# A change to a kernel

A Trainium2 kernel in raw Bass. Each change is traced through the code before it is run; then its result is given, and at the end why.

## The inputs

From the reference program:

~~~python
D_MODEL = 1024
BATCH = 1
SEQ = 1024
DEPTH = 2
DEC_BATCH = 8
DEC_SEQ = 16
PAST_LEN = 512
CHUNK = 64
N_MIXERS = 2
N_A = (DEPTH + 1) // 2
N_B = DEPTH // 2
A_HEADS = 16
A_KV_HEADS = 4
A_HEAD_DIM = D_MODEL // A_HEADS
A_GROUP = A_HEADS // A_KV_HEADS
IDX_HEADS = 8
IDX_DIM = 64
TOPK_MAX = 256
Q_BLOCK = 128
A_SPLITS = [A_HEADS * A_HEAD_DIM, A_KV_HEADS * A_HEAD_DIM, A_KV_HEADS * A_HEAD_DIM,
            IDX_HEADS * IDX_DIM, IDX_DIM, IDX_HEADS]
A_IN = sum(A_SPLITS)
GLA_HEADS = 4
GLA_DK = D_MODEL // 2 // GLA_HEADS
GLA_DV = D_MODEL // GLA_HEADS
GLA_RANK = 16
GLA_TAU = 16.0
GLA_CHUNK = 64
B_SPLITS = [GLA_HEADS * GLA_DK, GLA_HEADS * GLA_DK, GLA_HEADS * GLA_DV, D_MODEL, GLA_RANK]
B_IN = sum(B_SPLITS)
D_FF = 4 * D_MODEL
EPS = 1e-6
kernel_name = 'dsa_gla_streaming_encoder_step'
_drawn_inputs = setup_inputs
def setup_inputs(seed: int = 0) -> dict:
    key = jax.random.key(seed)
    ks = jax.random.split(key, 20)
    f32 = jnp.float32
    nrm = lambda k, shp, s: jax.random.normal(k, shp, f32) * s
    return {
        'x_prompt': nrm(ks[0], (BATCH, SEQ, D_MODEL), 1.0),
        'x_sample': nrm(ks[1], (DEC_BATCH, DEC_SEQ, D_MODEL), 1.0),
        'cache_k': nrm(ks[2], (N_A, DEC_BATCH, PAST_LEN, A_KV_HEADS, A_HEAD_DIM), 1.0),
        'cache_v': nrm(ks[3], (N_A, DEC_BATCH, PAST_LEN, A_KV_HEADS, A_HEAD_DIM), 1.0),
        'cache_kidx': nrm(ks[4], (N_A, DEC_BATCH, PAST_LEN, IDX_DIM), 1.0),
        'state_gla': nrm(ks[5], (N_B, DEC_BATCH, GLA_HEADS, GLA_DK, GLA_DV), 1.0),
        'norm_mix': 1.0 + nrm(ks[6], (DEPTH, D_MODEL), 0.01),
        'norm_ffn': 1.0 + nrm(ks[7], (DEPTH, D_MODEL), 0.01),
        'norm_final': 1.0 + nrm(ks[8], (D_MODEL,), 0.01),
        'a_w_in': nrm(ks[9], (N_A, D_MODEL, A_IN), D_MODEL ** -0.5),
        'a_w_o': nrm(ks[10], (N_A, A_HEADS * A_HEAD_DIM, D_MODEL), (A_HEADS * A_HEAD_DIM) ** -0.5),
        'b_w_in': nrm(ks[11], (N_B, D_MODEL, B_IN), D_MODEL ** -0.5),
        'b_w_a2': nrm(ks[12], (N_B, GLA_RANK, GLA_HEADS * GLA_DK), GLA_RANK ** -0.5),
        'b_b_a': nrm(ks[13], (N_B, GLA_HEADS * GLA_DK), 0.1),
        'b_norm': 1.0 + nrm(ks[14], (N_B, GLA_DV), 0.01),
        'b_w_o': nrm(ks[15], (N_B, GLA_HEADS * GLA_DV, D_MODEL), (GLA_HEADS * GLA_DV) ** -0.5),
        'ffn_w_up': nrm(ks[16], (DEPTH, D_MODEL, D_FF), D_MODEL ** -0.5),
        'ffn_w_down': nrm(ks[17], (DEPTH, D_FF, D_MODEL), D_FF ** -0.5),
    }
def setup_inputs(seed=0):
    import zlib
    import numpy as np
    out = dict(_drawn_inputs(seed))
    spreads = {}
    factors = {}
    for name, (base, spread) in spreads.items():
        noise = np.random.default_rng([zlib.crc32(name.encode()), seed]).standard_normal(out[name].shape)
        drawn = base * np.exp(spread * noise) if base else spread * noise
        out[name] = __import__('jax').numpy.asarray(drawn.astype(out[name].dtype))
    for name, factor in factors.items():
        out[name] = (out[name] * factor).astype(out[name].dtype)
    return out
~~~

## The kernel

This version passes the check below. Parts that the changes do not touch are left out, as marked.

~~~python
from contextlib import ExitStack
import numpy as np
import concourse.bass as bass
from concourse import mybir
F32 = mybir.dt.float32
F32R = mybir.dt.float32r
U32 = mybir.dt.uint32
BF16 = mybir.dt.bfloat16
F16 = mybir.dt.float16
ACT = mybir.ActivationFunctionType
ALU = mybir.AluOpType
AX = mybir.AxisListType
P = 128
D = 1024
KB = D // P
SEQ, DEC_B, DEC_T, PAST = 1024, 8, 16, 512
NT_P = SEQ // P
NT = NT_P + 1
TOK = NT * P
# ... lines 20 to 27 left out
GH, DK, DV, RANK = 4, 128, 256, 16
TAU = 16.0
B_IN = 2 * GH * DK + GH * DV + D + RANK
# ... lines 31 to 40 left out
class Block:
# ... lines 42 to 51 left out
    def sb(self, name, shape, dt=F32):
        return self.ctx.enter_context(self.nc.sbuf_tensor(f"{self.name}_{name}", shape, dt))
    def ps(self, name, shape, dt=F32):
        return self.ctx.enter_context(self.nc.psum_tensor(f"{self.name}_{name}", shape, dt))
    def sem(self, name):
        self.sems.append(self.nc.alloc_semaphore(f"{self.name}_{name}"))
        return self.sems[-1]
# ... lines 59 to 63 left out
class Shared:
    def __init__(self, nc, ctx, name, ident, weights=True, raw0=None):
        def sb(what, shape, dt=F32):
            return ctx.enter_context(nc.sbuf_tensor(f"{name}_{what}", shape, dt))
        self.ident, self.sb = ident, sb
# ... lines 69 to 76 left out
        sb = self.sb
        self.raw = TwoSlots(self.raw0, sb("w_raw1", [P, KB, CW])) if first_raw else sb("w_raw", [P, 2, KB, CW])
        self.whi, self.wlo = sb("w_hi", [P, 2, KB, CW], F32R), sb("w_lo", [P, 2, KB, CW], F32R)
class TokenStage:
    XS = 4
    def __init__(self, b, sh, tag="", src_dram=None, src_sb=None, ready=None, gamma=None, y=None, order=None, banks=None, there=()):
# ... lines 83 to 95 left out
        if self.normed:
# ... lines 97 to 99 left out
            self.mhalf = b.sb(tag + "mhalf", [P, 1])
# ... lines 101 to 109 left out
    def cols(self, t):
        return slice(self.order[t] * P, (self.order[t] + 1) * P)
# ... lines 112 to 141 left out
    def pool_consts(self, e):
        if self.normed:
            e.memset(self.mhalf[:, :], -0.5).then_inc(self.mhalf_ready, 1)
            e.wait_ge(self.mhalf_ready, 1)
    def pool_rstd(self, e, t):
        if self.normed:
            e.wait_ge(self.sumsq_ready, t + 1)
            e.tensor_scalar(self.ms[:, t:t + 1], self.ss[:, t:t + 1], 1.0 / D, EPS, ALU.mult, ALU.add)\
                .then_inc(self.ms_ready, 1)
            e.wait_ge(self.ms_ready, t + 1)
            e.tensor_tensor(self.rstd[:, t:t + 1], self.ms[:, t:t + 1], self.mhalf[:, :], ALU.pow)\
                .then_inc(self.rstd_ready, 1)
    def dve_norm(self, e, t):
        if self.normed:
# ... lines 156 to 164 left out
            e.scalar_tensor_tensor(self.u[:, t % 2, :], self.tile(t), self.rstd[:, t:t + 1], self.g[:, :],
                                   ALU.mult, ALU.mult).then_inc(self.u_ready, 1)
# ... lines 167 to 196 left out
class Gemm:
    NB = 4
    def __init__(self, b, sh, chunks, preset, slot0=0, h=None, residual=None, next_w=None, acc_ring=4, loaded=False, orders=None):
# ... lines 200 to 219 left out
        orders = orders or {}
        for ci, c in enumerate(chunks):
            M = c["w"].shape[1]
            if c["form"] == "T":
                us = [dict(c=ci, g=g, j=j, m=min(P, M - j), n=GW) for g in orders.get(ci, range(NG)) for j in range(0, M, P)]
            else:
                us = [dict(c=ci, g=t // GRP, t=t, m=P, n=M) for t in orders.get(ci, range(NT))]
# ... lines 227 to 232 left out
        self.of = [[u for u in units if u["c"] == ci] for ci in range(len(chunks))]
# ... lines 234 to 248 left out
    def first_part(self, r):
        return (slice(None), self.slot(0), slice(KB // 2 * r, KB // 2 * (r + 1)), slice(0, self.width(0)))
# ... lines 251 to 355 left out
    def dve_evacuate(self, dve, u):
# ... lines 357 to 359 left out
        if u["op"] == "resid":
            cols = self.h[:, u["t"], u["c"] * CW:u["c"] * CW + n]
            if self.residual is not None:
                dve.wait_ge(self.res_in[s], 16 * (i // self.NB + 1))
                dve.tensor_tensor(cols, src, self.res[:, s, 0:n], ALU.add).then_inc(self.unit_out, 1)
            else:
                dve.tensor_tensor(cols, src, cols, ALU.add).then_inc(self.unit_out, 1)
        elif u["op"] == "silu":
            dve.wait_ge(self.sig_done, u["sig_before"] + 1)
            dve.tensor_tensor(self.stage[0:m, s, 0:n], src, self.sig[0:m, s, 0:n], ALU.mult).then_inc(self.unit_out, 1)
        elif u["op"] == "copy":
            dve.tensor_copy(self.stage[0:m, s, 0:n], src).then_inc(self.unit_out, 1)
        else:
            dve.tensor_scalar(self.stage[0:m, s, 0:n], src, u["op"], None, ALU.mult).then_inc(self.unit_out, 1)
# ... lines 374 to 505 left out
def mlp_phase(nc, name, sh, h, w_up, w_down, next_gamma, next_w=None, y=None):
# ... lines 507 to 510 left out
    with Block(nc, name) as b:
# ... lines 512 to 534 left out
        with nc.Block() as block:
# ... lines 536 to 637 left out
            def _(dve):
                def body(i, first, last):
                    for u in range(UU):
                        g, j = u // FB, u % FB
                        dve.wait_ge(relu_done, i * UU + (u + 1))
                        dve.tensor_tensor(sq[:, u % 2, :], relu[:, u % 2, :], relu[:, u % 2, :], ALU.mult)\
# ... lines 644 to 649 left out
                    for v in range(DU):
# ... lines 651 to 653 left out
                        dve.tensor_tensor(cols, dn_acc[:, v % 3, :], cols, ALU.add).then_inc(added, 1)
# ... lines 655 to 676 left out
class Choice:
# ... lines 678 to 684 left out
    def dve_round(self, dve, t):
# ... lines 686 to 692 left out
        self.done[t] = self.done.get(t, 0) + 1
        if self.done[t] == ROUNDS:
            dve.wait_ge(self.replaced, self.rounds)
            dve.tensor_scalar(sc, sc, CUT, NEG, ALU.is_gt, ALU.mult).then_inc(self.bias_done, 1)
# ... lines 697 to 743 left out
class Found:
# ... lines 745 to 747 left out
        self.sums, self.rank, self.mark = b.sb("found_sums", [P, SEQ]), b.sb("found_rank", [P, SEQ], F16), b.sb("found_mark", [P, SEQ], BF16)
# ... lines 749 to 756 left out
    def dve_part(self, dve, i, part):
# ... lines 758 to 760 left out
        sums, rank, mark, at = self.sums[:, 0:L], self.rank[:, 0:L], self.mark[:, 0:L], y.bitcast(F32)
        self.wait(dve)
        if part == 0:
            self.step(dve.tensor_scalar(sums, sc, at, BIG, ALU.is_le, ALU.mult))
            self.wait(dve)
            self.step(dve.tensor_tensor_reduce(sums, sums, sc, 1.0, BIG, ALU.add, ALU.min, self.above[:, 0:1]))
        elif part == 1:
            self.step(dve.tensor_scalar(mark, sc, at, None, ALU.is_gt, ALU.add, accum_out=self.count[:, 0:1]))
# ... lines 769 to 772 left out
        elif part == 2:
            self.step(dve.tensor_scalar(mark, sc, at, None, ALU.is_gt, ALU.add, accum_out=self.count[:, 0:1]))
            self.wait(dve)
            self.step(dve.tensor_scalar(self.need[:, :], self.count[:, :], -1.0, float(TOPK_P), ALU.mult, ALU.add))
            self.step(dve.tensor_scalar(mark, sc, at, None, ALU.is_equal))
        elif part == 3:
            self.step(dve.tensor_tensor_scan(rank, mark, mark, 0.0, ALU.add, ALU.max))
            self.wait(dve)
            self.step(dve.scalar_tensor_tensor(rank, rank, self.need[:, 0:1], mark, ALU.is_gt, ALU.mult))
        else:
            self.step(dve.scalar_tensor_tensor(sc, sc, at, rank, ALU.is_lt, ALU.max))
            self.wait(dve)
            dve.tensor_scalar(sc, sc, NEG, None, ALU.mult).then_inc(self.bias_done, 1)
def project_and_score_phase(nc, name, sh, chunks, slot0, qiT, wt, ki_out, score, cache_ki, ki_new, same_frame, s_bias, found,
# ... lines 787 to 792 left out
    with Block(nc, name) as b:
# ... lines 794 to 803 left out
        qi_s = b.sb("qi_s", [ID, DEC_B, IH, DEC_T])
        ws_raw, ws = b.sb("ws_raw", [P, DEC_B]), b.sb("ws", [P, DEC_B])
# ... lines 806 to 808 left out
        sums = b.ps("sums", [P, 2, 512])
# ... lines 810 to 825 left out
        for x in range(DEC_B):
            steps.append([("s_turn", x + 1, 0)][:x + 1 < DEC_B] + [("s_dots", x, 0)])
# ... lines 828 to 840 left out
        def add_sums():
            took = 0.0
            while to_add:
                plan.append(("s_add", to_add.pop(0)[0], 0))
                took += 1.0
                if plan[-1][1] == DEC_B - 1:
                    plan.append(("s_score", 0, 0))
            return took
        def unit():
# ... lines 850 to 852 left out
            if steps:
                plan.extend(steps[0])
                to_add.extend([x[1], 0] for x in steps[0] if x[0] == "s_dots")
                took += sum(PE_COST.get(x[0], 0.0) for x in steps.pop(0))
# ... lines 857 to 910 left out
        with nc.Block() as block:
            @block.sync
            def _(sp):
# ... lines 914 to 954 left out
                def load_early_q(v):
# ... lines 956 to 958 left out
                    sp.wait_ge(summed, DEC_B)
# ... lines 960 to 967 left out
                for kind, t, ih in plan:
                    if kind == "s_turn" and t + CR < DEC_B:
# ... lines 970 to 972 left out
                    elif kind == "unit":
# ... lines 974 to 976 left out
                        for load in early_after.get(t["i"], ()):
# ... lines 978 to 1003 left out
            def _(pe):
# ... lines 1005 to 1018 left out
                for kind, t, ih in plan:
                    if kind == "unit":
                        gm.pe_unit(pe, t)
                    elif kind == "index":
# ... lines 1023 to 1027 left out
                        for j in range(k):
                            cols = slice(j * L // k, (j + 1) * L // k)
                            for x, keys in enumerate((ki_hi, ki_lo)):
                                mm = pe.matmul(dst[:, j, 0:L // k], q_split[:, NUMBER[t] % 2, ih, :], keys[:, cols],
# ... lines 1032 to 1052 left out
                    elif kind == "s_add":
# ... lines 1054 to 1057 left out
                        pe.matmul(sums[:, 0, 0:PAST], sel[:, t * P:(t + 1) * P], rl[:, m % RR, 0:PAST],
                                  start=(t == 0), stop=(t == DEC_B - 1))
                        pe.matmul(sums[:, 1, 0:DEC_T], sel[:, t * P:(t + 1) * P], rl[:, m % RR, PAST:L_S],
                                  start=(t == 0), stop=(t == DEC_B - 1)).then_inc(summed, 1)
# ... lines 1062 to 1115 left out
            def _(dve):
                se.dve_begin(dve)
                dve.wait_ge(w_loaded, 16)
                dve.tensor_scalar(w[:, :, :], w_raw[:, :, :], IH ** -0.5, None, ALU.mult).then_inc(w_done, 1)
                for r in range(2):
                    dve.wait_ge(ki_hi_done, r + 1)
                    cols = slice(r * 512, (r + 1) * 512)
# ... lines 1123 to 1126 left out
                for kind, t, x in plan:
                    if kind == "s_new":
                        dve.wait_ge(ws_in, 16 * (IH + 1))
                        dve.tensor_scalar(ws[:, :], ws_raw[:, :], IH ** -0.5, None, ALU.mult).then_inc(ws_done, 1)
                        dve.wait_ge(ws_done, 1)
                        dve.wait_ge(sel_zero, 1)
                        dve.tensor_tensor(sel[:, :].rearrange("p (s n) -> p s n", s=DEC_B)[:, :, 0:DEC_T],
                                          ident_of[:, :].unsqueeze(1).broadcast_to([P, DEC_B, DEC_T]),
                                          ws[:, :].unsqueeze(2).broadcast_to([P, DEC_B, DEC_T]), ALU.mult).then_inc(sel_done, 1)
                    elif kind == "s_score":
                        dve.wait_ge(summed, DEC_B)
                        dve.tensor_copy(s_score[:, 0:L_S], sums[:, :, :].rearrange("p j n -> p (j n)")[:, 0:L_S])\
                            .then_inc(s_score_out, 1)
                    elif kind == "s_round":
# ... lines 1141 to 1148 left out
                        if t == S_ROUNDS - 1:
                            dve.wait_ge(s_replaced, S_ROUNDS)
                            dve.tensor_scalar(s_bias[:, :], s_score[:, 0:L_S], CUT, NEG, ALU.is_gt, ALU.mult).then_inc(s_bias_done, 1)
                    elif kind == "index":
# ... lines 1153 to 1155 left out
                        if x == 0:
                            dve.tensor_scalar(sc, rl[:, rn % RR, 0:L], w[:, t, 0:1], None, ALU.mult).then_inc(scored, 1)
                        else:
                            dve.wait_ge(scored, n)
                            dve.scalar_tensor_tensor(sc, rl[:, rn % RR, 0:L], w[:, t, x:x + 1], sc, ALU.mult, ALU.add)\
# ... lines 1161 to 1173 left out
def attention_phase(nc, name, ident, qT, k_out, v_out, score, cache_k, cache_v, k_new, v_new, s_bias, o, found, begun,
                    pre_k, pre_nk, pre_q, spare_w, spare_x, next_w):
    SAMPLE, ORDER = NT_P, ATT_ORDER
    PROMPT = [t for t in ORDER if t != SAMPLE]
    GH4 = HEADS // KVH
    PAIRS, PB, L_S = KVH // 2, PAST // P, PAST + DEC_T
    assert DEC_B * PAIRS == HEADS
# ... lines 1181 to 1186 left out
    stream = lambda n: ((n - start_of[SAMPLE]) // PAIRS, n % PAIRS)
# ... lines 1188 to 1218 left out
    left = [t for t in CHOICE if t not in SEARCHED for _ in range(ROUNDS - begun.get(t, 0))]
# ... lines 1220 to 1230 left out
    with Block(nc, name) as b:
# ... lines 1232 to 1238 left out
        q_s, q_new = b.sb("q_streams", [P, PAIRS, DEC_B, P]), pre_q[:, 0:PAIRS * GH4 * P].rearrange("p (a g n) -> p a g n", a=PAIRS, g=GH4)
# ... lines 1240 to 1246 left out
        nv, ckT = b.sb("new_v", [DEC_T, DEC_B, KVH * HD]), b.sb("cached_kT", [P, 2, PAST])
        open_, none = b.sb("open", [P, T0, T0 * P]), b.sb("none", [P, L_S // 2])
        rows_of = b.sb("rows_of", [P, DEC_B, P], BF16)
# ... lines 1250 to 1261 left out
        ck_in, cv_in = ([b.sem(f"{what}_in{i}") for i in range(SR)] for what in ("ck", "cv"))
        q_hi_done, q_lo_done = b.sem("q_hi_done"), b.sem("q_lo_done")
        qs_done, k_doubled, k_lo_done, new_v_in = b.sem("qs_done"), b.sem("k_doubled"), b.sem("k_lo_done"), b.sem("new_v_in")
# ... lines 1265 to 1270 left out
        with nc.Block() as block:
            @block.sync
            def _(sp):
# ... lines 1274 to 1321 left out
                for i, t in enumerate(ORDER):
# ... lines 1323 to 1330 left out
                    rows = o[SEQ:TOK, :].rearrange("(s t) (a c) -> a t s c", t=DEC_T, a=PAIRS)
                    for r in range(2):
                        for g in range(GH4):
                            p0, c0 = r * HD + g * DEC_T, (r * GH4 + g) * HD
                            tile = ot[p0:p0 + DEC_T, i % 2, :].rearrange("p (s a d) -> p s a d", a=PAIRS, d=HD)
                            for a in range(PAIRS):
                                sp.dma_start(rows[a][:, :, c0:c0 + HD], tile[:, :, a, :]).then_inc(o_stored[i % 2], 16)
# ... lines 1338 to 1361 left out
            def _(pe):
# ... lines 1363 to 1377 left out
                def turn_keys(n):
                    (s, pair), i = stream(n), key_bank[n]
# ... lines 1380 to 1386 left out
                def logits(n):
# ... lines 1388 to 1390 left out
                    if t == SAMPLE:
                        s, pair = stream(n)
                        pe.wait_ge(turned_out, key_bank[n] + 1)
                        if n == 0:
                            pe.wait_ge(qs_done, 2 * PAIRS)
# ... lines 1396 to 1403 left out
                    else:
# ... lines 1405 to 1409 left out
                        for j in range(k):
                            cols = slice(j * L // k, (j + 1) * L // k)
                            for y, keys in enumerate((k_hi, k_lo)):
                                mm = pe.matmul(slot[:, n % 2, j, 0:L // k], q_split[:, x % 2, hd, :],
                                               keys[:, hd // GH4, cols], start=(y == 0), stop=(y == 1))
# ... lines 1415 to 1423 left out
                def stream_values(n):
# ... lines 1425 to 1428 left out
                    s, pair = stream(n)
# ... lines 1430 to 1437 left out
                def values(q, half):
# ... lines 1439 to 1457 left out
                for n in range(-1, N + 8):
# ... lines 1459 to 1468 left out
                    if n in VALUES_AT:
                        values(*VALUES_AT[n])
# ... lines 1471 to 1473 left out
            def _(act):
# ... lines 1475 to 1483 left out
                for pair in range(PAIRS):
                    act.activation(q_s[0:HD, pair, :, 0:HD].rearrange("p b (g t) -> p g b t", t=DEC_T),
                                   q_new[0:HD, pair, :, :].rearrange("p g (b t) -> p g b t", t=DEC_T), ACT.Copy)\
                        .then_inc(qs_done, 1)
# ... lines 1488 to 1498 left out
                def turn_out(n):
                    for x, i in enumerate(bank_of[n]):
# ... lines 1501 to 1509 left out
                        rows = P if (c1 - c0) % P == 0 else c1 - c0
                        cols = max(c1 - c0, P)
                        act.activation(probs_T[0:rows, probs_slot(n), c0:c0 + cols], psT[0:rows, i % 2, 0:cols], ACT.Copy)\
# ... lines 1513 to 1542 left out
            def _(dve):
                def prompt_keys_lo(r):
                    i, cols = prep_bank[r], slice(r * P, (r + 1) * P)
# ... lines 1546 to 1548 left out
                def finish(g):
# ... lines 1550 to 1555 left out
                    if ORDER[i] == SAMPLE:
# ... lines 1557 to 1559 left out
                        for r in range(2):
                            half = slice(r * HD, (r + 1) * HD)
                            src = pv[half, g % 2, :].rearrange("p (h c) -> p h c", h=GH4)
                            dve.tensor_tensor(dst[half], src[:, :, half], by[half], ALU.mult).then_inc(o_done, 1)
                    else:
# ... lines 1565 to 1569 left out
                        dve.tensor_tensor(dst, pv[:, q % 2, 2 * P:4 * P].rearrange("p (x r d) -> p r x d", x=2, r=2), by, ALU.mult)\
                            .then_inc(o_done, 1)
                dve.tensor_copy(rows_of[:, :, :].rearrange("p s (x f) -> p s x f", f=DEC_T),
                                ident[:, :].rearrange("p (s f) -> p s f", f=DEC_T).unsqueeze(2)
                                .broadcast_to([P, DEC_B, P // DEC_T, DEC_T])).then_inc(rows_done, 1)
                dve.wait_ge(qs_zero, 1)
                for pair in range(PAIRS):
                    dve.tensor_copy(q_s[HD:P, pair, :, HD:P].rearrange("p b (g t) -> p g b t", t=DEC_T),
                                    q_new[HD:P, pair, :, :].rearrange("p g (b t) -> p g b t", t=DEC_T)).then_inc(qs_done, 1)
                for n in range(N + 8):
                    if n < N:
# ... lines 1581 to 1595 left out
                        dve.tensor_tensor_reduce(pieces(lg[:, n % LR, 0:L], L), pieces(slot[:, n % 2, :, :], L),
                                                 bias, -1.0, -FILL, ALU.add, ALU.min,
# ... lines 1598 to 1606 left out
def same_frame_table():
    m = np.zeros((2, P, DEC_B, P), np.float32)
    for s in range(DEC_B):
# ... lines 1610 to 1614 left out
def project_and_level_phase(nc, name, sh, chunks, slot0, qT, kT, aT, w_a2, b_a, masks, starts, ends, A_d, qe_d, kdT_d, v, early):
    HW = GH * P
    NL = len(LEVELS)
    XR = 3
    with Block(nc, name) as b:
# ... lines 1620 to 1628 left out
        qe, kd, kdT = b.sb("qe", [P, 2, HW]), b.sb("kd", [P, HW]), b.sb("kdT", [P, 2, HW])
# ... lines 1630 to 1652 left out
        def step(*what):
            plan.append(what)
# ... lines 1655 to 1657 left out
        def prepare(n, upto):
            if n < len(level_list):
                for what in ("dist", "decay", "operands")[:upto]:
                    step(what, n)
# ... lines 1662 to 1684 left out
        with nc.Block() as block:
            @block.sync
            def _(sp):
                def load(t):
                    i, cols = t % 2, slice(t * P, (t + 1) * P)
# ... lines 1690 to 1715 left out
                for kind, x, *_ in plan:
# ... lines 1717 to 1722 left out
                    elif kind == "store":
                        i, rows = x % 2, slice(x * P, (x + 1) * P)
                        sp.wait_ge(g_out, last_g[x] + 1)
                        sp.dma_start(A_d[rows, :], A[:, i, :]).then_inc(A_stored[i], 16)
                        sp.wait_ge(qe_done, x + 1)
                        sp.dma_start(qe_d[rows, :], qe[:, i, :]).then_inc(qe_stored[i], 16)
                        sp.wait_ge(kdT_done, x + 1)
                        sp.dma_start(kdT_d[rows, :], kdT[:, i, :]).then_inc(kdT_stored[i], 16)
# ... lines 1731 to 1738 left out
            def _(pool):
# ... lines 1740 to 1742 left out
                for kind, x, *_ in plan:
                    if kind == "operands":
# ... lines 1745 to 1754 left out
                        pool.tensor_tensor(xs[:, :, 0, :], ks[:, :, 0, :], ds[:, :, 0, :], ALU.mult).then_inc(x_done, 1)
                        pool.tensor_tensor(xs[:, :, 1, :], qs[:, :, 1, :], ds[:, :, 1, :], ALU.mult).then_inc(x_done, 1)
                    elif kind == "decayed":
# ... lines 1758 to 1761 left out
                        pool.tensor_tensor(qe[:, i, :], q[:, i, :, :].rearrange("p h n -> p (h n)"), e_b[:, :], ALU.mult)\
# ... lines 1763 to 1766 left out
                        pool.tensor_tensor(kd[:, :], k[:, i, :, :].rearrange("p h n -> p (h n)"), e_end[:, :], ALU.mult)\
# ... lines 1768 to 1771 left out
            def _(pe):
                for kind, t, *more in plan:
# ... lines 1774 to 1786 left out
                    elif kind == "product":
# ... lines 1788 to 1794 left out
                        for hd in range(GH):
                            cols = slice(hd * P, (hd + 1) * P)
# ... lines 1797 to 1802 left out
                    elif kind == "turn":
# ... lines 1804 to 1806 left out
                        for hd in range(GH):
                            cols = slice(hd * P, (hd + 1) * P)
# ... lines 1809 to 1811 left out
            def _(act):
                gm.act_w_hi(act, 1)
                for kind, t, *_ in plan:
# ... lines 1815 to 1837 left out
                    elif kind == "from_start":
# ... lines 1839 to 1843 left out
                        act.activation(ends[:, GH * t:GH * t + HW // w], bcum[:, t % 2, w - 1::w], ACT.Exp,
# ... lines 1845 to 1850 left out
                    elif kind == "turned":
# ... lines 1852 to 1854 left out
                        act.activation(kdT[:, t % 2, :], tp[:, :], ACT.Copy).then_inc(kdT_done, 1)
            @block.vector
            def _(dve):
                dve.wait_ge(const_in, 16 * 2)
                for kind, t, *more in plan:
                    if kind == "sums":
# ... lines 1861 to 1866 left out
                            dve.wait_ge(eb_done, t - 1)
                            dve.wait_ge(ends_done, t - 1)
                        dve.tensor_tensor_scan(bcum[:, t % 2, :], start[:, int(t == NT_P), :], la[:, :], 0.0, ALU.mult, ALU.add)\
                            .then_inc(b_done, 1)
                    elif kind == "dist":
                        n, (tt, i) = t, level_list[t]
                        w = LEVELS[i]
                        if i == levels_of(tt)[0]:
                            dve.wait_ge(b_done, tt + 1)
                        if n >= 2:
                            dve.wait_ge(dec_done, n - 1)
                        bs, ds = halves(bcum[:, tt % 2, :], w), halves(dist[:, n % 2, :], w)
                        ref = bs[:, :, 0, w - 1:w].broadcast_to([P, HW // (2 * w), w])
                        dve.tensor_tensor(ds[:, :, 0, :], ref, bs[:, :, 0, :], ALU.subtract).then_inc(dist_done, 1)
                        dve.tensor_tensor(ds[:, :, 1, :], bs[:, :, 1, :], ref, ALU.subtract).then_inc(dist_done, 1)
                    elif kind == "product":
                        i, m = more[0], g_no[t, more[0]]
                        dve.wait_ge(g_done, m + 1)
                        mk = mask[:, i, :].unsqueeze(1).broadcast_to([P, GH, P])
                        g, dst = (z.rearrange("p (h n) -> p h n", h=GH) for z in (G[:, m % 2, :], A[:, t % 2, :]))
                        if i == NL:
                            if t >= 2:
                                dve.wait_ge(A_stored[t % 2], 16 * (t // 2))
                            dve.tensor_tensor(dst, g, mk, ALU.mult).then_inc(g_out, 1)
                        else:
                            dve.wait_ge(g_out, m)
                            dve.copy_predicated(dst, mk.bitcast(U32), g).then_inc(g_out, 1)
                    elif kind == "to_end":
                        if t >= 1:
                            dve.wait_ge(eend_done, t)
                        w = P if t < NT_P else DEC_T
                        bs = bcum[:, t % 2, :].rearrange("p (n w) -> p n w", w=w)
                        ref = bs[:, :, w - 1:w].broadcast_to([P, HW // w, w])
                        dve.tensor_tensor(d_end[:, :].rearrange("p (n w) -> p n w", w=w), ref, bs, ALU.subtract)\
                            .then_inc(dend_done, 1)
# ... lines 1902 to 1908 stand in the diff
    gain_no, loads_att, loads_v, n_att, n_v = {}, [], [], [0] * R, [0] * R
# ... lines 1910 to 1923 stand in the diff
        kdT_s, v_s = b.sb("kdT_s", [P, HW]), b.sb("v_s", [P, D])
        S, S_in = b.sb("S", [P, 2, GH, DV]), b.sb("S_in", [P, DEC_B, GH, DV])
        qe_s, kd_s = b.sb("qe_s", [P, DEC_B, GH, 2 * DEC_T]), b.sb("kd_s", [P, 2, HW])
        junk, ss, ms, rstd = b.sb("junk", [P, DV]), b.sb("ss", [P, 2, GH]), b.sb("ms", [P, 2, GH]), b.sb("rstd", [P, 2, GH])
        og = b.sb("og", [P, 2, D])
        op, dS = b.ps("o", [P, 2, GH, DV]), b.ps("dS", [P, GH, DV])
        const_in, sin_in, sample_in = b.sem("const_in"), b.sem("sin_in"), b.sem("sample_in")
        att_in, v_in, g_in = ([b.sem(f"{what}_in{i}") for i in range(R)] for what in ("att", "v", "g"))
        mhalf_done, qs_zero = b.sem("mhalf_done"), b.sem("qs_zero")
# ... lines 1933 to 1942 stand in the diff
                def load(i):
                    t, x = ST_ORDER[i], i % R
                    rw = slice(t * P, (t + 1) * P)
                    if i >= R:
                        sp.wait_ge(o_done, i - R + 1)
                    if i > 0 and t < NT_P:
                        sp.dma_start(kdT[:, x, :], kdT_d[rw, :]).then_inc(att_in[x], 16)
                    for dst, src in ((A, A_d), (qe, qe_d)) if i > 0 else ():
                        sp.dma_start(dst[:, x, :], src[rw, :]).then_inc(att_in[x], 16)
                    if i > 0 and t < NT_P:
                        sp.dma_start(vt[:, x, :], v[rw, :]).then_inc(v_in[x], 16)
                    if i >= R:
                        sp.wait_ge(silu_done, i - R + 1)
                    sp.dma_start(gt[:, x, :], g[rw, :]).then_inc(g_in[x], 16)
                load(0)
                load(1)
                sp.dma_start(rows[:, :], stream_of).then_inc(const_in, 16)
                sp.dma_start(bn[:, :], bc(b_norm, DV)).then_inc(const_in, 16)
                load(2)
                sp.dma_start(kdT_s[:, :], kdT_d[SEQ:TOK, :]).then_inc(sample_in, 16)
                sp.dma_start(v_s[:, :], v[SEQ:TOK, :]).then_inc(sample_in, 16)
                for i in range(R, NT):
                    for s in SIN_BEFORE.get(i, ()):
                        sp.dma_start(S_in[:, s, :, :], state[s].rearrange("h p n -> p h n")).then_inc(sin_in, 16)
                    load(i)
                sp.dma_start(sh.raw0[:, :, :], next_w.rearrange("(k p) n -> p k n", p=P)).then_inc(next_in, 16)
                for t in range(NT_P):
# ... lines 1970 to 1979 stand in the diff
                pool.memset(mhalf[:, :], -0.5).then_inc(mhalf_done, 1)
                pool.wait_ge(mhalf_done, 1)
                def gates(i):
                    x = gate[:, i % 2, :]
                    pool.wait_ge(sig_done, i + 1)
                    pool.tensor_tensor(x, x, gt[:, i % R, :], ALU.mult).then_inc(silu_done, 1)
                    if i == 0:
                        pool.wait_ge(const_in, 32)
                    pool.wait_ge(silu_done, i + 1)
                    x = x.rearrange("p (h n) -> p h n", h=GH)
                    pool.tensor_tensor(x, x, bn[:, :].unsqueeze(1).broadcast_to([P, GH, DV]), ALU.mult)\
                        .then_inc(gate_done, 1)
                pool.memset(qe_s[:, :, :, :], 0.0).then_inc(qs_zero, 1)
                gates(0)
                for i in range(NT):
                    pool.wait_ge(ss_done, GH * (i + 1))
                    if i >= 2:
                        pool.wait_ge(og_done, GH * (i - 1))
                    pool.tensor_scalar(ms[:, i % 2, :], ss[:, i % 2, :], 1.0 / DV, EPS, ALU.mult, ALU.add).then_inc(ms_done, 1)
                    pool.wait_ge(ms_done, i + 1)
                    pool.tensor_tensor(rstd[:, i % 2, :], ms[:, i % 2, :], mhalf[:, :], ALU.pow).then_inc(rstd_done, 1)
                    if i + 1 < NT:
                        gates(i + 1)
                    if i == 3:
                        at = ST_PLACE[NT_P]
                        pool.wait_ge(qs_zero, 1)
                        pool.wait_ge(att_in[at % R], loads_att[at])
                        for s in range(DEC_B):
                            cols, to = slice(s * DEC_T, (s + 1) * DEC_T), slice(s % 2 * DEC_T, (s % 2 + 1) * DEC_T)
                            src = qe[:, at % R, :].rearrange("p (h n) -> p h n", h=GH)
# ... lines 2010 to 2017 stand in the diff
                        mm = pe.matmul(dS[:, hd, :], keys[:, hd * P:(hd + 1) * P], values[:, hd * DV:(hd + 1) * DV],
# ... lines 2019 to 2031 stand in the diff
                        pe.wait_ge(sample_in, 32)
                    if i >= 2:
                        pe.wait_ge(og_done, GH * (i - 1))
                        pe.wait_ge(ss_done, GH * (i - 1))
                    for hd in range(GH):
                        cols = slice(hd * P, (hd + 1) * P)
                        vs = (vt[:, i % R, :] if t < NT_P else v_s)[:, hd * DV:(hd + 1) * DV]
                        mm = pe.matmul(op[:, i % 2, hd, :], A[:, i % R, cols], vs, start=True, stop=(t == 0))
                        if 1 <= t < NT_P:
                            if hd == 0:
                                pe.wait_ge(S_done, GH * (gain_no["prompt", t - 1] + 1))
                            mm = pe.matmul(op[:, i % 2, hd, :], qe[:, i % R, cols], S[:, (t - 1) % 2, hd, :],
                                           start=False, stop=True)
                        if t == NT_P:
                            for x in range(2):
                                for j in range(DEC_B // 2):
                                    two = slice(2 * DEC_T * j, 2 * DEC_T * (j + 1))
# ... lines 2049 to 2057 stand in the diff
            @block.scalar
            def _(act):
                def sigmoid(i):
                    act.wait_ge(g_in[i % R], 16 * (i // R + 1))
                    if i >= 2:
                        act.wait_ge(og_done, GH * (i - 1))
                    act.activation(gate[:, i % 2, :], gt[:, i % R, :], ACT.Sigmoid).then_inc(sig_done, 1)
                sigmoid(0)
                for i in range(NT):
                    if i + 1 < NT:
                        sigmoid(i + 1)
                    act.wait_ge(o_done, i + 1)
                    if i >= 2:
                        act.wait_ge(ms_done, i - 1)
                    for hd in range(GH):
                        n = GH * i + hd
                        if n >= 1:
                            act.wait_ge(ss_done, n)
                        act.activation(junk[:, :], op[:, i % 2, hd, :], ACT.Square, accum_out=ss[:, i % 2, hd:hd + 1])\
                            .then_inc(ss_done, 1)
                    if i >= 1:
                        nxt.act_hi(act, i - 1)
                nxt.act_hi(act, NT - 1)
# ... lines 2081 to 2092 stand in the diff
                            if hd == 0:
                                dve.wait_ge(S_done, GH * (gain_no["prompt", t - 1] + 1))
# ... lines 2095 to 2108 stand in the diff
                    if i >= 2:
                        dve.wait_ge(nxt.t_done, 2 * (i - 1))
                    for hd in range(GH):
# ... lines 2112 to 2122 stand in the diff
                    else:
                        dve.wait_ge(const_in, 32)
                        dve.wait_ge(sample_in, 32)
                        keys_of(0)
                        keys_of(1)
                    if i >= 2:
# ... lines 2129 to 2138 stand in the diff
def level_masks():
    s, t = np.arange(P)[:, None], np.arange(P)[None, :]
    ms = [(s // (2 * w) == t // (2 * w)) & (s % (2 * w) < w) & (t % (2 * w) >= w) for w in LEVELS]
    return np.stack(ms + [s == t]).astype(np.float32)
def scan_starts():
# ... lines 2144 to 2150 stand in the diff
            y_prompt, y_sample, k_prompt, v_prompt, kidx_prompt, gla_prompt,
            k_sample, v_sample, kidx_sample, gla_sample):
    xp, xs = x_prompt[0], x_sample.rearrange("b t d -> (b t) d")
    yp, ys = y_prompt[0], y_sample.rearrange("b t d -> (b t) d")
    def flat(ap, pattern):
        return ap.rearrange(pattern)
    k_p, v_p = (flat(z[0, 0], "s h d -> s (h d)") for z in (k_prompt, v_prompt))
    k_s, v_s = (flat(z[0], "b t h d -> (b t) (h d)") for z in (k_sample, v_sample))
    ki_p, ki_s = kidx_prompt[0, 0], flat(kidx_sample[0], "b t d -> (b t) d")
    c_k, c_v = (flat(z[0], "b s h d -> b s (h d)") for z in (cache_k, cache_v))
    def dram(name, rows, cols):
        return nc.dram_tensor(name, (rows, cols), F32, kind="Internal").ap()
    qT, qiT, wt, o = dram("qT", D, TOK), dram("qiT", IH * ID, TOK), dram("wt", TOK, IH), dram("o", TOK, D)
    gq, gk, ga = dram("gq", GH * DK, TOK), dram("gk", GH * DK, TOK), dram("ga", RANK, TOK)
    gv, gg, hd = dram("gv", TOK, D), dram("gg", TOK, D), dram("hd", TOK, D)
    A_d, qe_d, kdT_d = dram("A", TOK, GH * P), dram("qe", TOK, GH * P), dram("kdT", TOK, GH * P)
    def either(p, s):
        return lambda t: p[t * P:(t + 1) * P, :] if t < NT_P else s[:, :]
    def to_T(dst, r0, cols=CW):
        return lambda u: [(dst[r0 + u["j"]:r0 + u["j"] + u["m"], u["g"] * GW:(u["g"] + 1) * GW],
                           lambda s, m=u["m"]: s[0:m, :])]
    def to_N(tile, c0=0, n=CW, s0=0):
        return lambda u: [(tile(u["t"])[:, c0:c0 + n], lambda s: s[:, s0:s0 + n])]
    def both(f, g):
        return lambda u: f(u) + g(u)
    def chunk(w, c0, n, form, op, out):
        return dict(w=w[:, c0:c0 + n], form=form, op=op, out=out)
    with ExitStack() as ctx:
        ident = ctx.enter_context(nc.sbuf_tensor("ident", [P, P], F32))
        ident_in = ctx.enter_context(nc.semaphore("ident_in"))
        with nc.Block() as block:
            @block.sync
            def _(sp):
                sp.dma_start(ident[:, :], ident_table).then_inc(ident_in, 16)
                sp.wait_ge(ident_in, 16)
# ... lines 2186 to 2192 left out
        rest = [chunk(w0, QW, CW, "N", "copy", to_N(either(k_p, k_s))),
                chunk(w0, QW + KW, CW, "N", "copy", to_N(either(v_p, v_s)))]
        rest += [chunk(w0, c, CW, "T", HD ** -0.5, to_T(qT, c)) for c in range(0, QW, CW)]
        spare, spare_2 = (ctx.enter_context(ExitStack()) for _ in range(2))
        with ExitStack() as scope:
# ... lines 2198 to 2200 left out
            pre = [scope.enter_context(nc.sbuf_tensor(f"pre_{what}", [P, n], F32))
                   for what, n in (("k", PAST // P * KVH * HD), ("nk", 3 * KVH * HD), ("q", DEC_B * (P + DEC_T)))]
# ... lines 2203 to 2209 left out
            attention_phase(nc, "att", ident, qT, k_p, v_p, score, c_k, c_v, k_s, v_s, s_bias, o, found, begun,
# ... lines 2211 to 2218 left out
        early = [ctx.enter_context(nc.sbuf_tensor(f"early_{what}", [P, n], F32))
                 for what, n in (("A", HK), ("qe", HK), ("kdT", HK), ("v", D))]
        ends = ctx.enter_context(nc.sbuf_tensor("ends", [P, GH * (NT_P + DEC_B)], F32))
        with ExitStack() as scope:
# ... lines 2223 to 2233 left out
            project_and_level_phase(nc, "proj1b", sh, rest, len(first) % 2, gq, gk, ga, b_w_a2[0], b_b_a[0],
                                    masks, starts, ends, A_d, qe_d, kdT_d, gv, early)
# ... lines 2236 to 2238 left out
        state_phase(nc, "state", sh, A_d, qe_d, kdT_d, gv, gg, ends, b_norm[0], state_gla[0], stream_of,
# ... lines 2240 to 2247 left out
OUTPUTS = [(1, SEQ, D), (DEC_B, DEC_T, D), (1, 1, SEQ, KVH, HD), (1, 1, SEQ, KVH, HD), (1, 1, SEQ, ID),
           (1, 1, GH, DK, DV), (1, DEC_B, DEC_T, KVH, HD), (1, DEC_B, DEC_T, KVH, HD), (1, DEC_B, DEC_T, ID),
           (1, DEC_B, GH, DK, DV)]
def kernel(**inputs):
# ... lines 2252 to 2254 left out
    arrays = {name: np.ascontiguousarray(inputs[name]) for name in INPUTS}
    arrays |= {"ident": np.eye(P, dtype=np.float32), "same_frame": same_frame_table(), "level_masks": level_masks(),
# ... lines 2257 to 2264 left out
~~~

## The check

Each version is built for the chip and then run in the instruction-level simulator with its race detector on. The run must end, and the outputs must be finite and agree with the reference within bounds. A version can fail by a data race, a semaphore race, a deadlock, NaN or inf, wrong values, a read of memory that it has not written, or a refusal by the build. The simulator fills memory that was never written with NaN and refuses most reads of bytes that still belong to an earlier tile.

## Change 1, to the kernel above

~~~diff
--- before.py
+++ after.py
@@ -1902,7 +1902,7 @@
 ST_ORDER = (0, 1, 2, 3, 4, NT_P, 5, 6, 7)
 ST_PLACE = {t: i for i, t in enumerate(ST_ORDER)}
 SIN_BEFORE = {3: (0, 1, 2), 4: (3, 4, 5), 5: (6, 7)}
-ST_STREAMS = {5: (0, 1, 2), 6: (3, 4, 5), 7: (6, 7)}
+ST_GROUPS = {5: (0, 1, 2), 6: (3, 4, 5), 7: (6, 7)}
 def state_phase(nc, name, sh, A_d, qe_d, kdT_d, v, g, ends, b_norm, state, stream_of, prompt_state, sample_state, next_w, early):
     HW = GH * P
     R = 3
@@ -1910,14 +1910,14 @@
     for i, t in enumerate(ST_ORDER):
         if t < NT_P:
             gain_no["prompt", t] = len(gain_no)
-            for x in ST_STREAMS.get(t, ()):
-                gain_no["stream", x] = len(gain_no)
+            for x in ST_GROUPS.get(t, ()):
+                gain_no["group", x] = len(gain_no)
         n_att[i % R] += 0 if i == 0 else 48 if t < NT_P else 32
         n_v[i % R] += 16 if 0 < i and t < NT_P else 0
         loads_att.append(n_att[i % R])
         loads_v.append(n_v[i % R])
     with Block(nc, name) as b:
-        rows, bn, mhalf = b.sb("rows", [P, DEC_B]), b.sb("bn", [P, DV]), b.sb("mhalf", [P, GH])
+        rows, bn, mhalf = b.sb("rows", [P, 4]), b.sb("bn", [P, DV]), b.sb("mhalf", [P, GH])
         A, qe, kdT, vt = (TwoSlots(tile, *(b.sb(f"{what}{r}", [P, n]) for r in range(1, R)))
                           for tile, what, n in zip(early, ("A", "qe", "kdT", "v"), (HW, HW, HW, D)))
         gt, gate = b.sb("g", [P, R, D]), b.sb("gate", [P, 2, D])
@@ -1933,10 +1933,12 @@
         sig_done, silu_done, gate_done = b.sem("sig_done"), b.sem("silu_done"), b.sem("gate_done")
         dS_done, S_done, o_done = b.sem("dS_done"), b.sem("S_done"), b.sem("o_done")
         ss_done, ms_done, rstd_done, og_done = b.sem("ss_done"), b.sem("ms_done"), b.sem("rstd_done"), b.sem("og_done")
-        qs_done, kds_done = b.sem("qs_done"), b.sem("kds_done")
+        qs_done, kds_done, group_done = b.sem("qs_done"), b.sem("kds_done"), b.sem("group_done")
         s_stored, next_in = b.sem("s_stored"), b.sem("next_in")
         nxt = TokenStage(b, sh, tag="next_", src_sb=lambda i: og[:, i % 2, :],
                          ready=lambda e, i: e.wait_ge(og_done, GH * (i + 1)), order=ST_ORDER)
+        def group(n):
+            return n // 2, (2 * (n % 2), 2 * (n % 2) + 1)
         with nc.Block() as block:
             @block.sync
             def _(sp):
@@ -1970,10 +1972,13 @@
                     if t == NT_P - 1:
                         sp.wait_ge(S_done, GH * (gain_no["prompt", t] + 1))
                         sp.dma_start(prompt_state.rearrange("h p n -> p h n"), S[:, t % 2, :, :]).then_inc(s_stored, 16)
-                    for s in ST_STREAMS.get(t, ()):
-                        sp.wait_ge(S_done, GH * (gain_no["stream", s] + 1))
-                        sp.dma_start(sample_state[s].rearrange("h p n -> p h n"), S_in[:, s, :, :]).then_inc(s_stored, 16)
-                sp.wait_ge(s_stored, 16 * (DEC_B + 1))
+                    for n in ST_GROUPS.get(t, ()):
+                        y, heads = group(n)
+                        sp.wait_ge(S_done, GH * (gain_no["group", n] + 1))
+                        for hd in heads:
+                            sp.dma_start(sample_state.rearrange("(j y) h p n -> y h p j n", y=4)[y, hd],
+                                         S_in[:, y::4, hd, :]).then_inc(s_stored, 16)
+                sp.wait_ge(s_stored, 16 * (2 * DEC_B + 1))
                 sp.wait_ge(next_in, 16)
             @block.gpsimd
             def _(pool):
@@ -2010,8 +2015,8 @@
                             pool.tensor_copy(qe_s[:, s, :, to], src[:, :, cols]).then_inc(qs_done, 1)
             @block.tensor
             def _(pe):
-                def gains(what, x, keys, values):
-                    n = gain_no[what, x]
+                def gains(t, keys, values):
+                    n = gain_no["prompt", t]
                     for hd in range(GH):
                         if n >= 1 and hd % 2 == 0:
                             pe.wait_ge(S_done, GH * (n - 1) + hd + 2)
@@ -2019,13 +2024,22 @@
                                        start=True, stop=True)
                         if hd % 2 == 1:
                             mm.then_inc(dS_done, 1)
+                def group_gains(g):
+                    n, (y, heads) = gain_no["group", g], group(g)
+                    pe.wait_ge(kds_done, y + 1)
+                    pe.wait_ge(S_done, GH * n)
+                    for hd in heads:
+                        for j in range(2):
+                            rows = slice(P // 2 * j, P // 2 * (j + 1))
+                            pe.matmul(dS[:, 2 * j + hd % 2, :], kd_s[rows, y % 2, hd * P:(hd + 1) * P],
+                                      v_s[rows, hd * DV:(hd + 1) * DV], start=True, stop=True).then_inc(group_done, 1)
                 for i, t in enumerate(ST_ORDER):
                     if i > 0:
                         pe.wait_ge(att_in[i % R], loads_att[i])
                     if t < NT_P:
                         if i > 0:
                             pe.wait_ge(v_in[i % R], loads_v[i])
-                        gains("prompt", t, kdT[:, i % R, :], vt[:, i % R, :])
+                        gains(t, kdT[:, i % R, :], vt[:, i % R, :])
                     else:
                         pe.wait_ge(qs_done, DEC_B)
                         pe.wait_ge(sin_in, 16 * DEC_B)
@@ -2049,9 +2063,8 @@
                                     mm = pe.matmul(op[two, i % 2, hd, :], qe_s[:, 2 * j + x, hd, :],
                                                    S_in[:, 2 * j + x, hd, :], start=False, stop=(x == 1))
                     mm.then_inc(o_done, 1)
-                    for s in ST_STREAMS.get(t, ()):
-                        pe.wait_ge(kds_done, s + 1)
-                        gains("stream", s, kd_s[:, s % 2, :], v_s)
+                    for n in ST_GROUPS.get(t, ()):
+                        group_gains(n)
                     if i >= 1:
                         nxt.pe_transpose(pe, i - 1)
                 nxt.pe_transpose(pe, NT - 1)
@@ -2081,12 +2094,11 @@
             @block.vector
             def _(dve):
                 def states(t):
-                    n = gain_no["prompt", t]
                     if t >= 2:
                         dve.wait_ge(o_done, ST_PLACE[t - 1] + 1)
                     for hd in range(GH):
                         if hd % 2 == 0:
-                            dve.wait_ge(dS_done, 2 * n + hd // 2 + 1)
+                            dve.wait_ge(dS_done, 2 * t + hd // 2 + 1)
                         if t == 0:
                             dve.tensor_copy(S[:, 0, hd, :], dS[:, hd, :]).then_inc(S_done, 1)
                         else:
@@ -2095,14 +2107,15 @@
                             dve.scalar_tensor_tensor(S[:, t % 2, hd, :], S[:, (t - 1) % 2, hd, :],
                                                      ends[:, GH * t + hd:GH * t + hd + 1], dS[:, hd, :],
                                                      ALU.mult, ALU.add).then_inc(S_done, 1)
-                def stream_states(s):
-                    n = gain_no["stream", s]
-                    for hd in range(GH):
-                        if hd % 2 == 0:
-                            dve.wait_ge(dS_done, 2 * n + hd // 2 + 1)
-                        c = GH * NT_P + hd * DEC_B + s
-                        dve.scalar_tensor_tensor(S_in[:, s, hd, :], S_in[:, s, hd, :], ends[:, c:c + 1],
-                                                 dS[:, hd, :], ALU.mult, ALU.add).then_inc(S_done, 1)
+                def group_states(g):
+                    y, heads = group(g)
+                    dve.wait_ge(group_done, 4 * (g + 1))
+                    for j in range(2):
+                        for hd in heads:
+                            s = 4 * j + y
+                            c = GH * NT_P + hd * DEC_B + s
+                            dve.scalar_tensor_tensor(S_in[:, s, hd, :], S_in[:, s, hd, :], ends[:, c:c + 1],
+                                                     dS[:, 2 * j + hd % 2, :], ALU.mult, ALU.add).then_inc(S_done, 1)
                 def post(i):
                     dve.wait_ge(rstd_done, i + 1)
                     dve.wait_ge(gate_done, i + 1)
@@ -2112,11 +2125,10 @@
                         cols = slice(hd * DV, (hd + 1) * DV)
                         dve.scalar_tensor_tensor(og[:, i % 2, cols], op[:, i % 2, hd, :], rstd[:, i % 2, hd:hd + 1],
                                                  gate[:, i % 2, cols], ALU.mult, ALU.mult).then_inc(og_done, 1)
-                def keys_of(s):
-                    if s >= 2:
-                        dve.wait_ge(dS_done, 2 * (gain_no["stream", s - 2] + 1))
-                    dve.tensor_scalar(kd_s[:, s % 2, :], kdT_s[:, :], rows[:, s:s + 1], None, ALU.mult)\
-                        .then_inc(kds_done, 1)
+                def keys_of(y):
+                    if y >= 2:
+                        dve.wait_ge(group_done, 8 * (y - 1))
+                    dve.tensor_scalar(kd_s[:, y % 2, :], kdT_s[:, :], rows[:, y:y + 1], None, ALU.mult).then_inc(kds_done, 1)
                 for i, t in enumerate(ST_ORDER):
                     if t < NT_P:
                         states(t)
@@ -2129,10 +2141,10 @@
                         nxt.dve_lo(dve, i - 2)
                     if i >= 1:
                         post(i - 1)
-                    for s in ST_STREAMS.get(t, ()):
-                        stream_states(s)
-                        if s + 2 < DEC_B:
-                            keys_of(s + 2)
+                    for n in ST_GROUPS.get(t, ()):
+                        group_states(n)
+                        if n % 2 == 1 and n // 2 + 2 < 4:
+                            keys_of(n // 2 + 2)
                 nxt.dve_lo(dve, NT - 2)
                 post(NT - 1)
                 nxt.dve_lo(dve, NT - 1)
@@ -2144,7 +2156,7 @@
     c = np.arange(GH * P)
     return np.stack([c % P != 0, c % DEC_T != 0]).astype(np.float32)
 def stream_rows():
-    return (np.arange(P)[:, None] // DEC_T == np.arange(DEC_B)[None, :]).astype(np.float32)
+    return (np.arange(P)[:, None] // DEC_T % 4 == np.arange(4)[None, :]).astype(np.float32)
 def encoder(nc, x_prompt, x_sample, cache_k, cache_v, cache_kidx, state_gla, norm_mix, norm_ffn, norm_final,
             a_w_in, a_w_o, b_w_in, b_w_a2, b_b_a, b_norm, b_w_o, ffn_w_up, ffn_w_down,
             ident_table, same_frame, masks, starts, stream_of,
~~~

### Trace

1. Hunks in order.
- `ST_STREAMS` is renamed `ST_GROUPS`, same values; `gain_no` keys become `"group"`, numbering unchanged.
- `rows` shrinks to `[P, 4]`.
- New semaphore `group_done`; new helper `group(n)` giving `y = n // 2` and a head pair.
- SP: two stores per group from `S_in[:, y::4, hd, :]`; final wait `s_stored` at `16 * (2 * DEC_B + 1)`.
- PE: `gains` handles prompt tiles only; new `group_gains` issues four matmuls into PSUM `dS` over 64-partition halves of `kd_s` and `v_s`, each incrementing `group_done`.
- PE loop calls `group_gains(n)`.
- DVE `states`: the `dS_done` wait uses `t` in place of `n`.
- DVE `group_states` replaces `stream_states`; it reads `dS[:, 2 * j + hd % 2, :]` and updates `S_in`.
- `keys_of(y)` waits on `group_done`; it is called after odd groups.
- `stream_rows()` becomes a `[128, 4]` table.

2. Numbering. Over `ST_ORDER`: prompts 0 to 4 get 0 to 4; prompt 5 gets 5, groups 0, 1, 2 get 6, 7, 8; prompt 6 gets 9, groups 3, 4, 5 get 10, 11, 12; prompt 7 gets 13, groups 6, 7 get 14, 15. `states` and `group_states` each add 4 to `S_done`, so `GH * (gain_no + 1)` still marks the end of each entry. The total is 64.

3. `dS_done`. Only `gains` increments it now, twice per prompt tile, in order t = 0 to 7. `2 * t + hd // 2 + 1` gives 1, 2 at t = 0, then 11, 12 at t = 5, then 15, 16 at t = 7. One in-order producer, and every value is reached.

4. Arithmetic. Sample token row p belongs to stream `p // 16`. `rows[:, y]` is 1 where `p // 16 % 4 == y`, so streams y (rows 0 to 63) and y + 4 (rows 64 to 127). Matmul j contracts over partitions `64j:64j+64`, leaving stream `4 * j + y`, which is the `s` of `group_states`. Both operands start at the same partition, 0 or 64, and the output is 128 partitions by 256 fp32. Group 0: y = 0, heads (0, 1). Group 5: y = 2, heads (2, 3). Group 7: y = 3, heads (2, 3). All 32 (stream, head) pairs are covered once. The store view `(j y)` with y = 4 maps stream `4j + y`, matching `y::4`; partitions stay on dim 0 with 1 KiB contiguous runs. Stores: 16 plus the prompt state, 17 × 16 = 272, equal to the final wait. `rows` and the table are both `[128, 4]`, and `const_in` still reaches 32.

5. Banks of `dS`. Shape `[P, 4, 256]` fp32, 1 KiB per slot: slots 0, 1 in the first bank, slots 2, 3 in the second. In `group_gains` the order is hd outer, j inner. Group 0 writes slot 0 (rows 0, first bank), slot 2 (rows 64, second bank), slot 1 (rows 0, first bank), slot 3 (rows 64, second bank). Do two row tiles write one bank together? The Trainium skill, PSUM — Partial Sum Buffer, states that two TensorE writes from different row tiles of one tiling mode into one bank and quadrant collide. Here `2 * j + hd % 2` puts j = 0 in the first bank only and j = 1 in the second only. Within a group each bank has a single row tile. Between groups, `pe.wait_ge(S_done, GH * n)` stands in front. Every matmul has `start=True, stop=True`, so cleared written-bits harm no open sum.

6. Neighbours of `group_gains` on PE. In front stand the `op` matmuls of tile t, which write the separate tensor `op` (banks of its own, 4 KiB per half). The last `dS` writer before group 0 is `gains(5)`; the wait `S_done >= 24` means `states(5)` has read all four slots after `dS_done` 12. Behind comes `nxt.pe_transpose`, whose banks are left out, then `gains(6)` with n = 9. It waits `S_done >= 32 + 0 + 2 = 34` before hd 0 and `>= 36` before hd 2. Is the first bank free at 34? `group_states(2)` runs j outer: increments 33, 34 read slots 0, 1, and 35, 36 read slots 2, 3. PE then writes the first bank while DVE reads the second. Those two increments follow `group_done >= 12`, so the full-height matmul also comes after all half-height writes completed. For `gains(7)`, n = 13: waits 50 and 52, after group 5's increments 49 to 52. The j-outer order closes the suspicion.

7. `group_states(g)` waits `group_done >= 4 * (g + 1)`: 4 for g = 0, 16 for g = 3, 32 for g = 7. The Trainium skill, TensorE: Matmul & The Clock Gate, states that matmuls start and end in program order, tiled ones included. PE cannot go past that count, since the next group waits for this group's `S_done`. The four DVE updates touch distinct `S_in[:, s, hd, :]`, each once in the whole phase.

8. `S_in` readers and writers. Loads complete before PE passes `sin_in >= 128` at i = 5. The sample matmuls reading `S_in` end with `o_done` 6; `states(5)` waits `o_done >= ST_PLACE[4] + 1 = 5` only, but `group_done` 4 comes from later matmuls on the same in-order engine, so the sample reads have ended before group 0's update. Each store waits `S_done` for its group: 28 for group 0, 64 for group 7. Later updates touch other (stream, head) slices than a store in flight.

9. `kd_s` ring. `keys_of(0)` and `keys_of(1)` run at i = 5 (`kds_done` 1, 2). After group 1, `keys_of(2)` waits `group_done >= 8`: groups 0, 1, the readers of slot 0, are done. After group 3, `keys_of(3)` waits 16: groups 2, 3, readers of slot 1, are done. Groups 5 and 7 give 4 and 5, not below 4, so no call. PE waits `kds_done >= y + 1`: group 4 needs 3, group 6 needs 4. Both slots are written in full before any read.

10. `v_s` is read by PE after `pe.wait_ge(sample_in, 32)` at i = 5, which precedes every group.

11. Removed waits: the `S_done` and `dS_done` waits for streams, one per two heads, replaced by steps 6 and 7; the `dS_done` wait in `keys_of`, replaced in step 9.

12. Deadlock. At i = 6, PE runs `gains(5)`, `op`, groups 0 to 2, transpose of the tile at i = 5 (`NT_P`). DVE runs `states(5)`, `dve_lo(4)`, `post(5)`, then groups. Group 1 on PE needs `S_done` 28, which lies behind `post(5)`; that needs `nxt.t_done` for tile 3 and `rstd_done` 6, both produced from PE work at i ≤ 5. `dve_lo(4)` needs `og_done` from `post(4)` at i = 5 through `act_hi(4)`; the `TokenStage` bodies are left out. ACT at i = 6 waits `o_done` 7, issued before the groups. At i = 7, group 4 needs `kds_done` 3, issued during i = 6. At i = 8, group 6 needs `kds_done` 4, issued after group 3. No printed wait forms a cycle.

13. Weighing. Counts, indices and values agree. The riskiest new access is the pair of half-height row-tile matmuls into `dS`, kept to separate banks by `2 * j + hd % 2` and fenced by `pe.wait_ge(S_done, GH * n)` and `dve.wait_ge(group_done, 4 * (g + 1))`. The forecast is that this version passes.

Verdict before the run: it passes the check (chance of passing: 80 in 100).

### Result

The version passed the check. It also gave the right result on a Trainium2 chip.

## Why change 1 passed

A near version failed with a data race:

~~~text
PsumBankConflict: PSUM bank conflict (core 0): PE WRITE(state_dS) and the earlier PE WRITE(state_dS) both use PSUM bank 4, partitions 0-31, and nothing orders them: the earlier instruction is PE instruction #11448 and engine PE is only synchronized with PE instructions through #11439. PSUM collision: two Tensor Engine matmuls from different row tiles (stationary operands at SBUF partitions 0 and 32, tiling mode 32x128) write the same PSUM bank quadrant (partitions 0-127 and 0-127) without ordering. The PE array runs different row tiles of one tiling mode concurrently; on trn2 this is NRT error 1004 (PSUM_COLLISION) at 4 or more fp32 columns per matmul and silently wrong sums at 1-2 columns.
[cut]
~~~

From that version to this one (the hunks that bear on the fault; 8 others are left out):

~~~diff
--- before.py
+++ after.py
@@ -2025,13 +2026,12 @@
                             mm.then_inc(dS_done, 1)
                 def group_gains(g):
-                    n, (x, hd) = gain_no["group", g], group(g)
-                    pe.wait_ge(kds_done, x + 1)
+                    n, (y, heads) = gain_no["group", g], group(g)
+                    pe.wait_ge(kds_done, y + 1)
                     pe.wait_ge(S_done, GH * n)
-                    for j in range(DEC_B // 2):
-                        rows = slice(2 * DEC_T * j, 2 * DEC_T * (j + 1))
-                        mm = pe.matmul(dS[:, j, :], kd_s[rows, x, hd * P:(hd + 1) * P], v_s[rows, hd * DV:(hd + 1) * DV],
-                                       start=True, stop=True)
-                        if j % 2 == 1:
-                            mm.then_inc(dS_done, 1)
+                    for hd in heads:
+                        for j in range(2):
+                            rows = slice(P // 2 * j, P // 2 * (j + 1))
+                            pe.matmul(dS[:, 2 * j + hd % 2, :], kd_s[rows, y % 2, hd * P:(hd + 1) * P],
+                                      v_s[rows, hd * DV:(hd + 1) * DV], start=True, stop=True).then_inc(group_done, 1)
                 for i, t in enumerate(ST_ORDER):
                     if i > 0:
~~~

The place most open to a fault is `group_gains`, where matmuls on partial row tiles write PSUM `dS`. The Trainium skill, PSUM — Partial Sum Buffer, states that TensorE writes from different row tiles of one tiling mode into one bank and quadrant collide, and the message gives the same rule. `dS` is `[P, 4, 256]` fp32, 1 KiB per slot, so slots 0, 1 share one 2 KiB bank and slots 2, 3 share the other.

The near version wrote `dS[:, j, :]` from 32-row tiles `slice(2 * DEC_T * j, 2 * DEC_T * (j + 1))`. Trips j = 0 and j = 1 start at partitions 0 and 32 and land in slots 0 and 1, one bank, with no wait between them. That is the pair named: "stationary operands at SBUF partitions 0 and 32", bank 4.

The passing version uses two 64-row tiles and the slot `2 * j + hd % 2`. Rows 0 to 63 write only slots 0, 1 and rows 64 to 127 only slots 2, 3, so each bank has one row tile. `pe.wait_ge(S_done, GH * n)` keeps each group behind the VectorE reads of the previous entry. `dve.wait_ge(group_done, 4 * (g + 1))` keeps VectorE out of both banks until all four matmuls have ended.

The trace in hindsight. Step 5 decided it: `2 * j + hd % 2` gives each row tile its own bank, the condition the near version broke. 

Steps 6 and 12 rested on left-out lines: the banks of `nxt.pe_transpose`, and the `TokenStage` bodies behind `t_done`, `dve_lo` and `act_hi`. The pass settles both for the check, with no bank conflict beside the transposes and no cycle of waits. The trace named no second fault.

To carry over. When a change splits a contraction into matmuls whose operands start at different partitions, map each output slot to its 2 KiB PSUM bank and check that no bank and quadrant is written by two row tiles of one tiling mode without a wait or an explicit drain between them.
